# A change to a kernel

A Trainium2 kernel in Tile. Each change is traced through the code before it is run; then its result is given, and at the end why.

## The inputs

From the reference program:

~~~python
D_MODEL = 1024
BATCH = 1
SEQ = 128
DEPTH = 2
DEC_BATCH = 1
DEC_SEQ = 1024
PAST_LEN = 128
GRID_W = 64
N_HEADS = 8
N_KV_HEADS = 2
HEAD_DIM = 64
ATTN_WIDTH = N_HEADS * HEAD_DIM
KV_WIDTH = N_KV_HEADS * HEAD_DIM
CONV_WIDTH = D_MODEL // 4
CONV_GROUPS = 4
CONV_KSIZE = 31
HYENA_WIDTH = D_MODEL // 4
HYENA_ORDER = 2
HYENA_SHORT = 3
HYENA_POS_BANDS = 16
HYENA_POS_DIM = 1 + 2 * HYENA_POS_BANDS
HYENA_FILTER_HIDDEN = 64
HYENA_MIN_DECAY = math.log(1e-2) / 1.5
HYENA_MAX_DECAY = math.log(1e-2) / 0.3
MIX_WIDTH = ATTN_WIDTH + CONV_WIDTH + HYENA_WIDTH
IN_WIDTH = ATTN_WIDTH + 2 * KV_WIDTH + 2 * CONV_WIDTH + (HYENA_ORDER + 1) * HYENA_WIDTH
IN_SPLITS = (ATTN_WIDTH, ATTN_WIDTH + KV_WIDTH, ATTN_WIDTH + 2 * KV_WIDTH,
             ATTN_WIDTH + 2 * KV_WIDTH + 2 * CONV_WIDTH)
FFN_DIM = 2816
FFN_KSIZE = 3
ROPE_BASE = 10000.0
NORM_EPS = 1e-6
Q_BLOCK = 128
kernel_name = "hybrid_conv_gqa_hyena_prefix_dit_step"
~~~

## The kernel

This version passes the check below. Parts that the changes do not touch are left out, as marked.

~~~python
import math
from contextlib import ExitStack
import numpy as np
import concourse.bass as bass
import concourse.tile as tile
from concourse import mybir
F32 = mybir.dt.float32
F32R = mybir.dt.float32r
AF = mybir.ActivationFunctionType
ALU = mybir.AluOpType
AX = mybir.AxisListType
DM = 1024
NP = 128
L = 1024
NT = NP + L
DEPTH = 2
EPS = 1e-6
SQH = math.sqrt(0.5)
SEG = [(0, 384), (384, 768), (768, 1152)]
PARTS = {0: [(0, 0, 128), (1, 128, 384)], 1: [(1, 384, 768)], 2: [(1, 768, 1152)]}
V_N1, V_N2, V_BMOD, V_QN, V_KN, V_CW, V_CB, V_GW, V_GB, V_PB = 0, 8, 16, 64, 65, 66, 128, 130, 132, 134
V_SW, V_SB, V_FW, V_FB, V_FN, NV = 136, 154, 160, 292, 336, 344
RESIDUES = [0, 4, 2, 6, 1, 5, 3, 7]
PAIRS = [(0, 4), (2, 6), (1, 3), (5, 7)]
MIX = [6, 7, 4, 5, 0, 1, 2, 3]
def _split(a):
    a = np.asarray(a, np.float64)
    m, e = np.frexp(a)
    hi = np.ldexp(np.round(m * 4096.0) / 4096.0, e)
    lo = a - hi
    m, e = np.frexp(lo)
    lo = np.ldexp(np.round(m * 4096.0) / 4096.0, e)
    return hi.astype(np.float32), lo.astype(np.float32)
def _constants():
# ... lines 35 to 43 left out
    def pack(mats, pairs):
        out = []
        for pr in pairs:
            h = [_split(m) for r in pr for m in mats[r]]
            out.append(np.concatenate([x[0] for x in h] + [x[1] for x in h], axis=1))
        return np.stack(out)
# ... lines 50 to 54 left out
        o.append(np.concatenate([x[0] for x in h] + [x[1] for x in h], axis=1))
# ... lines 56 to 60 left out
    z, win = [], []
    delta = np.abs(np.linspace(math.log(1e-2) / 1.5, math.log(1e-2) / 0.3, 256, dtype=np.float32))
    for n in (NP, L):
        t = np.linspace(0.0, 1.0, n, dtype=np.float32)[:, None]
        w = np.float32(2.0 * math.pi) * np.arange(n, dtype=np.float32)[:, None] / np.float32(n)
        b = np.linspace(1e-4, 15, 16, dtype=np.float32)[None, :]
        z.append(np.concatenate([t, np.cos(b * w), np.sin(-b * w)], axis=-1).T)
        win.append(np.exp(-t * delta[None, :]))
    c["ztab"] = np.concatenate(z, axis=1).astype(np.float32)
    ws = win[1].reshape(128, 8, 256)
    c["win"] = np.concatenate([ws, win[0][:, None, :]], axis=1).astype(np.float32).reshape(128, 9 * 256)
    inv_f = np.float32(10000.0) ** (-np.arange(0, 32, 2, dtype=np.float32) / np.float32(32))
    t = np.arange(L)
    cs = np.zeros((128, 2, L), np.float32)
    for d in range(64):
        pos = (t // 64 if d < 32 else t % 64).astype(np.float32)
        ang = pos * inv_f[d % 16]
        cs[d, 0] = cs[d + 64, 0] = np.cos(ang)
# ... lines 79 to 81 left out
    m = np.zeros((128, 260), np.float32)
# ... lines 83 to 88 left out
    c["cst"] = m
    return c
P3_PRIO, P4_PRIO, FIN_PRIO = (75, 45), (170, 140), (170, 120, 0)
SEGF = [(0, 386, 0, 386), (386, 770, 386, 770), (770, 1154, 770, 1152)]
P2_TAPS, TAPS_PRIO = 6, 300
SIDE_TAPS = 10
ORDER = [([10, 11, 12, 13, 14, 15, 0, 4, 5, 1, 8, 6, 9, 7, 2, 3], 9), ([10, 11, 12, 13, 14, 15, 0, 4, 5, 1, 8, 6, 9, 7, 2, 3], 9)]
MX_LAG = 1
def MX_NOW(j, half):
    return j == 0 and half == 0
class Kern:
    def __init__(self, ctx, tc, ins, outs, dbg=None):
        self.tc, self.nc, self.i, self.o = tc, tc.nc, ins, outs
        self.dbg = dbg or {}
        self.one = ctx.enter_context(tc.tile_pool(name="one", bufs=1))
        self.wp = ctx.enter_context(tc.tile_pool(name="wp", bufs=2))
        self.sm = ctx.enter_context(tc.tile_pool(name="sm", bufs=2))
        self.dp = ctx.enter_context(tc.tile_pool(name="dp", bufs=1, space=bass.MemoryType.DRAM))
        self.pa = ctx.enter_context(tc.tile_pool(name="pa", bufs=1, space=bass.MemoryType.PSUM))
        self.n = 0
        self.kept = {}
        self.wl_eng = tc.nc.gpsimd
        self.norm_pool = (2, 5)
    def uid(self):
        self.n += 1
        return self.n
    def ring(self, ctx, name, m, t, side=None):
        r = {}
        if m:
            r["m"] = self.pool(ctx, name + "m", m, side)
        r["t"] = self.psum(ctx, name + "t", t, side)
        return r
    def psum(self, ctx, name, bufs, side=None):
        return ctx.enter_context(self.tc.tile_pool(name=name, bufs=bufs, space=bass.MemoryType.PSUM, side=side, reuse_waits="tile"))
    def use(self, r):
        self.r = r
    def stream(self, gen, r):
        while True:
            old, self.r = self.r, r
            try:
                x = next(gen, Kern)
            finally:
                self.r = old
            if x is Kern:
                return
            yield x
    def pool(self, ctx, name, bufs, side=None):
        return ctx.enter_context(self.tc.tile_pool(name=name, bufs=bufs, side=side, reuse_waits="tile"))
    def M(self, name, dt=F32):
        return self.r["m"].tile([128, 512], dt, tag="m", name=name)
    def T(self, name):
        return self.r["t"].tile([128, 512], F32, tag="t", name=name)
    def N(self, name, tag, bufs, dt=F32):
        return (self.rp if tag == "rp" else self.np).tile([128, 384], dt, tag=tag, name=name, bufs=bufs)
    def A(self, name):
        return self.pa.tile([128, 512], F32, tag="t", name=name)
    def small(self, shape, name, dt=F32, bufs=2):
        return self.sm.tile(shape, dt, tag=name, name=name, bufs=bufs)
    def dram(self, shape, name):
        return self.dp.tile(shape, F32, name=name, tag=name)
    def dump(self, name, ap, off=None):
        if name in self.dbg:
            d = self.dbg[name]
            self.nc.sync.dma_start(d if off is None else off(d), ap)
    def act(self, out, in_, f=AF.Identity, **k):
        return self.nc.scalar.activation(out, in_, f, **k)
    def tt(self, out, a, b, op, eng=None):
        return (eng or self.nc.vector).tensor_tensor(out, a, b, op=op)
    def add(self, out, a, b, eng=None):
        return self.tt(out, a, b, ALU.add, eng)
    def sub(self, out, a, b, eng=None):
        return self.tt(out, a, b, ALU.subtract, eng)
    def mul(self, out, a, b, eng=None):
        return self.tt(out, a, b, ALU.mult, eng)
    def stt(self, out, a, s, b, op0, op1, eng=None):
        return (eng or self.nc.vector).scalar_tensor_tensor(out, a, s, b, op0=op0, op1=op1)
    def hilo(self, hi, lo, src, hi_eng="act", lo_eng=None):
        if hi_eng == "act":
            self.nc.scalar.copy(hi, src)
        else:
            hi_eng.tensor_copy(hi, src)
        self.tt(lo, src, hi.bitcast(F32), ALU.subtract, lo_eng)
    def mm(self, out, l, r, start, stop):
        self.nc.tensor.matmul(out, l, r, start=start, stop=stop)
    def mm3(self, out, lh, ll, rh, rl, start, stop):
        self.mm(out, lh, rh, start, False)
        self.mm(out, lh, rl, False, False)
        self.mm(out, ll, rh, False, stop)
    def tr(self, out, in_):
        n = in_.shape[0]
        self.nc.tensor.transpose(out, in_, self.ident[:n, :n])
    def const(self, out, name, k):
        if (name, k) in self.kept:
            self.nc.sync.dma_start(out.bitcast(F32), self.kept[name, k][:])
        else:
            self.nc.gpsimd.dma_start(out, self.i[name][k])
            d = self.kept[name, k] = self.dram(list(out.shape), f"{name}{k}r")
            self.nc.sync.dma_start(d[:], out.bitcast(F32))
    def wload(self, src):
        nc = self.nc
        raw = self.wp.tile([128, 512], F32, tag="wr", name="wraw", bufs=2)
        wh = self.wp.tile([128, 512], F32R, tag="wh", name="whi", bufs=4)
        wl = self.wp.tile([128, 512], F32R, tag="wl", name="wlo", bufs=4)
        nc.sync.dma_start(raw[:], src)
        self.hilo(wh[:], wl[:], raw[:], lo_eng=self.wl_eng)
        return wh, wl
    def wqueue(self, srcs, ahead=2, prio=0):
        q, got, pos = list(srcs), [], [0]
        def get(more=ahead):
            k = pos[0]
            pos[0] += 1
            while len(got) < min(len(q), k + 1 + more):
                with self.tc.high_priority(offset=prio):
                    got.append(self.wload(q[len(got)]))
            w, got[k] = got[k], None
            return w
        return get
    def dense(self, w, xh, xl, name, by_seg=False, order=range(8), segs=SEG, tick=None):
        ts = [self.T(name) for _ in segs]
        def part(h, wh, wl, t, a, b):
            for k in range(4):
                n = 4 * h + k
                c = order[n]
                self.mm3(t[:, : b - a], wh[:, 128 * k : 128 * k + 128], wl[:, 128 * k : 128 * k + 128],
                         xh[c][:, a:b], xl[c][:, a:b], n == 0, n == 7)
# ... lines 214 to 218 left out
        else:
            for h in range(2):
                wp = w()
                for n, (t, (a, b)) in enumerate(zip(ts, segs)):
                    part(h, *wp, t, a, b)
                    if tick is not None:
                        tick(3 * h + n)
        return ts
    def setup(self):
        nc, i = self.nc, self.i
        cst = self.one.tile([128, 260], F32, name="cst")
        nc.sync.dma_start(cst[:], i["cst"])
        self.ident, self.blk, self.sel, self.inv1k = cst[:, :128], cst[:, 128:256], cst[:, 256:258], cst[:, 258:260]
        self.eps = self.one.tile([128, 2], F32, name="eps")
        nc.vector.memset(self.eps[:, 0:1], EPS)
        nc.vector.memset(self.eps[:, 1:2], 64 * EPS)
        cd = self.one.tile([128, 16], F32, name="cd")
        nc.sync.dma_start(cd[:], i["cond"])
        self.vec = []
        for l in range(DEPTH):
            v = self.one.tile([128, NV], F32, name=f"vec{l}")
            nc.sync.dma_start(v[:], i["vec"][l])
            self.vec.append(v)
        self.modT = [self.one.tile([128, 2, 48], F32, name=f"mod{l}") for l in range(DEPTH)]
        self.aff = [self.one.tile([128, 2, 2, 8], F32, name=f"aff{l}") for l in range(DEPTH)]
        self.cwh = [self.one.tile([128, 62], F32, name=f"cwh{l}") for l in range(DEPTH)]
        self.cws = [self.one.tile([128, 30], F32, name=f"cws{l}") for l in range(DEPTH)]
        self.gnh = [self.one.tile([128, 4], F32, name=f"gnh{l}") for l in range(DEPTH)]
        for l in range(DEPTH):
            nc.vector.tensor_scalar(self.cwh[l][:], self.vec[l][:, V_CW : V_CW + 62], 0.5, None, op0=ALU.mult)
            h = self.cwh[l][:].rearrange("p (c k) -> p c k", c=2)
            self.add(self.cws[l][:].rearrange("p (c k) -> p c k", c=2), h[:, :, 0:30:2], h[:, :, 1:31:2])
            nc.vector.tensor_scalar(self.gnh[l][:], self.vec[l][:, V_GW : V_GW + 4], 0.5, None, op0=ALU.mult)
        self.cpad = self.one.tile([128, 8, 32], F32, name="cpad")
        nc.gpsimd.memset(self.cpad[:], 0.0)
        self.act(self.cpad[:, :, 0:2], cd[:].rearrange("p (a b) -> p a b", a=8), AF.Silu)
        self.hidD = self.dram([128, NT], "hidD")
        self.khD = [self.dram([2, 4, 128, 1024], f"khD{l}") for l in range(DEPTH)]
        self.khP = [self.dram([2, 128, 512], f"khP{l}") for l in range(DEPTH)]
        self.xD = self.dram([128, 8, NT], "xD")
        self.g1D = self.dram([5, 128, 512], "g1D")
        self.g2D = self.dram([2, 128, 1153], "g2D")
        self.mixD = [self.dram([2, 8, 128, NT], f"mixD{l}") for l in range(DEPTH)]
        self.qD = self.dram([4, 2, 128, L], "qD")
        self.kD = self.dram([2, 128, NT], "kD")
        self.vD = self.dram([128, 8, 2, 64], "vD")
        self.qpD = self.dram([4, 128, 128], "qpD")
        self.kpD = self.dram([128, 128], "kpD")
        self.vpD = self.dram([128, 128], "vpD")
        self.uD = self.dram([2, 128, NT], "uD")
        self.cD = self.dram([2, 128, NT], "cD")
    def mod(self, l, b, wm, n):
        nc, m = self.nc, None
        for k0 in range(0, 8, n):
            ws = []
            for k in range(k0, k0 + n):
                w = wm.tile([128, 2048], F32, tag="wm", name="wmod")
# ... lines 276 to 282 left out
            if m is None:
                m = wm.tile([128, 512], F32, tag="modm", name="modm", bufs=1)
# ... lines 285 to 301 left out
        yield
    def rms_acc(self, acc, c, x, seg, eng=None):
        a, b = seg
        self.rms_add(acc[:, a:b], x[:, a:b], c == 0, eng)
    def rms_add(self, acc, x, first, eng):
        if first:
            self.act(acc, x, AF.Square)
        else:
            m = self.M("sq")[:, : x.shape[-1]]
            self.act(m, x, AF.Square)
            self.add(acc, acc, m, eng)
    def rms_of(self, acc, seg):
        nc = self.nc
        a, b = seg
        t = self.A("rms")
        for j in range(3):
            self.mm(t[:, 2 * j : 2 * j + 2], acc[:, a + 128 * j : a + 128 * j + 128], self.inv1k, True, True)
        sd = self.small([128, 3], "sd")
        self.act(sd[:], t[:, 0:6].rearrange("p (a b) -> p a b", b=2)[:, :, 0], AF.Sqrt, bias=self.eps[:, 0:1])
        rr = self.small([128, 3], "rr")
        nc.vector.reciprocal(rr[:], sd[:])
        return rr
    def rms_rows(self, rr):
        R = self.A("rmsb")
        for j in range(3):
            self.mm(R[:, 128 * j : 128 * j + 128], rr[:, j : j + 1].to_broadcast([128, 128]), self.ident, True, True)
        m = self.N("rms", "nsq", 3)
        self.nc.scalar.copy(m[:], R[:, :384])
        return m
    def norm_seg(self, l, which, x, rr, hh, hl, s):
        nc, sh, g = self.nc, 0 if which == 0 else 24, self.nc.gpsimd
        a, b = SEG[s]
        R = self.rms_rows(rr)
        for c in range(8):
            y, xc = self.N("nt", "nw", 4), x(c, a, b)
            hi, lo = hh[c][:, a:b], hl[c][:, a:b]
            AB = [(u - a, v - a, self.aff[l][:, which, cond, c : c + 1], self.modT[l][:, cond, sh + c : sh + c + 1]) for cond, u, v in PARTS[s]]
# ... lines 339 to 348 left out
    def normed_dense2(self, l, which, x, hh, hl, w, name, prio):
        ws = [[w(0), w(0)] for _ in range(2)]
        def part(h, n, t, s):
            a, b = SEG[s]
            for k in range(4):
                for n_, t_ in zip(n, t):
                    wh, wl = ws[n_][h]
                    self.mm3(t_[:, : b - a], wh[:, 128 * k : 128 * k + 128], wl[:, 128 * k : 128 * k + 128],
                             hh[4 * h + k][:, a:b], hl[4 * h + k][:, a:b], h + k == 0, h == 1 and k == 3)
        def norm(s, rr):
            self.norm_seg(l, which, x, rr, hh, hl, s)
        with self.tc.high_priority(offset=prio[0]):
# ... lines 361 to 363 left out
        rr = self.rms_of(self.acc, SEG[1])
# ... lines 365 to 367 left out
        rr = self.rms_of(self.acc, SEG[2])
# ... lines 369 to 383 left out
    def sums64(self, xs, t=None, n0=0):
        t = self.A("s64") if t is None else t
        n = n0
        for x in xs:
            for j in range(0, x.shape[-1], 128):
                self.mm(t[:, 2 * n : 2 * n + 2], x[:, j : j + 128], self.sel, True, True)
                n += 1
        return t[:, : 2 * n].rearrange("p (n e) -> p n e", e=2)
    def bcast64(self, r, n0, n1, name):
        R = self.A(name)
        for j in range(n0, n1):
            for u in range(2):
                self.mm(R[64 * u : 64 * u + 64, 128 * (j - n0) : 128 * (j - n0) + 128],
                        r[:, j, u : u + 1].to_broadcast([128, 64]), self.ident, True, True)
        return R
    def sin(self, y, n):
        nc = self.nc
        MAG = 12582912.0
        c1 = 6.28125
        c2 = float(np.ldexp(np.round(np.ldexp(2 * math.pi - c1, 20)), -20))
        c3 = 2 * math.pi - c1 - c2
        nc.vector.tensor_scalar(n, y, 1.0 / (2 * math.pi), MAG, op0=ALU.mult, op1=ALU.add)
        nc.vector.tensor_scalar(n, n, MAG, None, op0=ALU.subtract)
        for c in (c1, c2, c3):
            self.stt(y, n, -c, y, ALU.mult, ALU.add)
        pi = 3.1415925
        nc.vector.tensor_scalar(y, y, pi, -pi, op0=ALU.min, op1=ALU.max)
        self.act(y, y, AF.Sin)
    def filter_mlp(self, fp):
        nc, i = self.nc, self.i
        z, n = fp.tile([128, NT], F32, tag="z", name="z"), fp.tile([128, 384], F32, tag="sn", name="sn")
        y = [fp.tile([128, NT], F32, tag="y0", name="y0"), z]
        hw = fp.tile([128, 259], F32, tag="hw", name="hw")
# ... lines 417 to 430 left out
    def filt_taps(self, l, o, r):
# ... lines 432 to 434 left out
        else:
            w = f.p.tile([128, 256], F32, tag="win", name="win", bufs=2)[:]
# ... lines 437 to 448 left out
        x = f.p.tile([128, 1024], F32R, tag="fe", name="eos", bufs=2)
        self.hilo(x[:, 0:512], x[:, 512:1024], eo[:])
        return x
    def filt_mat(self, p, r, bufs, keep=True):
        t = p.tile([128, 768], F32R, tag="fm", name="fmt", bufs=bufs)
        if keep:
            self.const(t[:], "dfte", r)
        else:
            self.nc.gpsimd.dma_start(t[:], self.i["dfte"][r])
        return t
    def filt(self, l, fp, eng=None, mats=None):
        nc = self.nc
        class f:
            p = fp
            hid = fp.tile([65, NT], F32, tag="fhid", name="fhid", bufs=1)
# ... lines 464 to 471 left out
        for o in range(2):
            f.w3[o] = fp.tile([65, 512], F32, tag="fw3", name="fw3", bufs=1)
# ... lines 474 to 477 left out
            f.hb[o] = fp.tile([1, 256], F32, tag="fhb", name="fhb", bufs=1)
# ... lines 479 to 482 left out
    def filt_one(self, l, o, eng):
        nc, f = self.nc, self.f
        xs = {}
        def two(name):
            t = f.p.tile([128, 1024], F32, tag="fb", name=name, bufs=7)
            return t[:, 0:512], t[:, 512:1024]
        def comp(r, c):
            x, mt = xs[r]
            t = self.T("fc")
            for half in range(2):
                m = c + half
                self.mm3(t[:, 256 * half : 256 * half + 256], mt[:, 128 * m : 128 * m + 128], mt[:, 384 + 128 * m : 512 + 128 * m],
                         x[:, 256 * half : 256 * half + 256], x[:, 512 + 256 * half : 768 + 256 * half], True, True)
            return t
        def load(r):
            xs[r] = (self.filt_taps(l, o, r), f.mats[r] if o == 0 and f.mats else self.filt_mat(f.p, r, 3 - l))
        def ahead(r):
            n = RESIDUES.index(r) + 1
            if n < 8:
                load(RESIDUES[n])
# ... lines 503 to 540 left out
        A, B = self.M("fA")[:], self.M("fB")[:]
        C, D = d1i, d3r
# ... lines 543 to 549 left out
        def v(x):
            return x.rearrange("p (c x) -> p c x", c=2)
        for n, (E, X, sc) in enumerate(((E0, O0, 1.0), (E2, O2, 1.0))):
            t = f.p.tile([128, 1024], F32, tag="fb", name="fK", bufs=7)
# ... lines 554 to 558 left out
        for n, sc in ((2, SQH), (3, -SQH)):
            t = f.p.tile([128, 1024], F32, tag="fb", name="fK", bufs=7)
# ... lines 561 to 566 left out
    def filt_prompt(self, l, o, eng=None):
        nc, f = self.nc, self.f
        x = self.filt_taps(l, o, 8)
        F = f.p.tile([128, 768], F32R, tag="fm", name="fmt", bufs=3 - l)
# ... lines 571 to 573 left out
        for half in range(2):
# ... lines 575 to 580 left out
    def H(self, name, dt=F32):
        return self.hy.tile([128, 1024], dt, tag="h", name=name)
    def short(self, l, m, ts):
        nc, v = self.nc, self.vec[l]
        raw = self.hs.tile([128, 1156], F32, tag="raw", name="raw", bufs=1)
# ... lines 586 to 592 left out
        z = self.hs.tile([128, 1156], F32, tag="zs", name="zs", bufs=3)
# ... lines 594 to 599 left out
    def to_tokens(self, zz, ra, rb):
        t = self.T("tok")
        for u, r in enumerate((ra, rb)):
            for c in range(2):
                self.tr(t[:, 256 * u + 128 * c : 256 * u + 128 * c + 128], zz[c][:, 129 + r : 1153 : 8])
        return t
    def to_tokens_p(self, zz):
        t = self.T("tokp")
        for c in range(2):
            self.tr(t[:, 128 * c : 128 * c + 128], zz[c][:, 0:128])
        return t
    def hy_v(self, zz):
        self.u = {}
        for q in (0, 2, 1, 3):
            t = self.to_tokens(zz, q, q + 4)
            x = self.H("u", F32R)
            self.hilo(x[:, 0:512], x[:, 512:1024], t[:])
            for n, r in enumerate((q, q + 4)):
                self.u[r] = (x[:, 256 * n : 256 * n + 256], x[:, 512 + 256 * n : 768 + 256 * n])
        t = self.to_tokens_p(zz)
        self.up = self.hq.tile([128, 512], F32R, tag="up", name="up", bufs=1)
        self.hilo(self.up[:, 0:256], self.up[:, 256:512], t[:, 0:256])
    def hy_g1(self, zz):
        nc = self.nc
        t = self.to_tokens_p(zz)
        g = self.M("g1")
        nc.scalar.copy(g[:, :256], t[:, :256])
        nc.sync.dma_start(self.g1D[4, :, :256], g[:, :256])
        for n, (ra, rb) in enumerate(PAIRS):
            t = self.to_tokens(zz, ra, rb)
            g = self.M("g1")
            nc.scalar.copy(g[:], t[:])
            nc.sync.dma_start(self.g1D[n], g[:])
            yield
    def load_g1(self, n):
        g = self.hq.tile([128, 512], F32, tag="g1", name="g1l", bufs=1)
        w = 512 if n < 4 else 256
        self.nc.sync.dma_start(g[:, :w], self.g1D[n, :, :w])
        return g[:, :w]
    def hy_prompt(self, l, o):
        nc = self.nc
        FG = self.hq.tile([128, 1024], F32R, tag="fm", name="pmat", bufs=2)
        for n in range(2):
            self.const(FG[:, 512 * n : 512 * n + 512], "dftp", n)
        F, G = FG[:, 0:512], FG[:, 512:1024]
        X = self.T("xp")
# ... lines 646 to 648 left out
        K = self.hq.tile([128, 1024], F32, tag="kh", name="khatp", bufs=2)
# ... lines 650 to 652 left out
        def v(x):
            return x.rearrange("p (c x) -> p c x", c=2)
        K = v(K[:, :512])
# ... lines 656 to 667 left out
    def hy_conv(self, l, o, mid):
        nc = self.nc
        eng = nc.gpsimd
        def v2(x):
            return x.rearrange("p (c x) -> p c x", c=2)
        def sw(x):
            return v2(x)[:, ::-1, :]
        def v4(t):
            return t[:].rearrange("p (n x) -> p n x", n=4)
        def two(name):
            t = self.H(name)
            return t[:, 0:512], t[:, 512:1024]
        def part(F, n, r):
            t = self.T("ft")
            uh, ul = self.u[r]
            for c in range(2):
                j = 128 * (2 * n + c)
                self.mm3(t[:, 256 * c : 256 * c + 256], F[:, j : j + 128], F[:, 512 + j : 640 + j], uh, ul, True, True)
            return t
        def sd(q):
            F = self.hq.tile([128, 1024], F32R, tag="fm", name="fmat", bufs=2)
            self.const(F[:], "dftf", q)
            a = part(F, 0, q)
            m = self.M("ta")
            nc.scalar.copy(m[:], a[:])
            b = part(F, 1, q + 4)
            s, d = two("sd")
            self.add(s, m[:], b[:])
            self.sub(d, m[:], b[:])
            return s, d
# ... lines 698 to 714 left out
        A, C, B, D = (t[:, 256 * k : 256 * k + 256] for k in range(4))
# ... lines 716 to 719 left out
        J, K_ = two("jk")
# ... lines 721 to 725 left out
        Y = []
        for n in range(4):
            X = self.H("X")
# ... lines 729 to 739 left out
            K = self.hq.tile([128, 1024], F32, tag="kh", name="khat", bufs=2)
            nc.sync.dma_start(K[:], self.khD[l][o, n])
            def kb(c):
                return K[:, 512 * c : 512 * c + 512].unsqueeze(1).to_broadcast([128, 2, 512])
# ... lines 744 to 769 left out
        V, W = two("vw")
# ... lines 771 to 785 left out
        for n in range(4):
            Z = self.H("Z")
# ... lines 788 to 800 left out
            F = self.hq.tile([128, 1024], F32R, tag="fm", name="imat", bufs=2)
# ... lines 802 to 809 left out
    def hyena(self, l, za, zb):
# ... lines 811 to 813 left out
        def mid0():
            t = self.hy_prompt(l, 0)
            m = self.M("u2p")
            self.mul(m[:, 0:256], t[:, 0:256], self.load_g1(4))
            self.up = self.hq.tile([128, 512], F32R, tag="up", name="up", bufs=1)
            self.hilo(self.up[:, 0:256], self.up[:, 256:512], m[:, 0:256])
# ... lines 820 to 833 left out
        def mid1():
            for c in range(2):
                g = self.hs.tile([128, 1156], F32, tag="zs", name="g2", bufs=3)
                nc.sync.dma_start(g[:, :1153], self.g2D[c])
                g2.append(g)
                out.append(self.hs.tile([128, NT], F32, tag="zs" if c else "raw", name="hyo", bufs=3 if c else 1))
# ... lines 840 to 861 left out
        yield
    def mix_out(self, l, c, x, a, b):
        nc = self.nc
        for p in range(0, b - a, 512):
            n = min(512, b - a - p)
            h, lo = self.M("mh", F32R), self.M("ml", F32R)
            self.hilo(h[:, :n], lo[:, :n], x[:, p : p + n])
            nc.sync.dma_start(self.mixD[l][0, c, :, a + p : a + p + n], h[:, :n].bitcast(F32))
            nc.sync.dma_start(self.mixD[l][1, c, :, a + p : a + p + n], lo[:, :n].bitcast(F32))
        self.dump(f"mix{l}", x, lambda d: d[:, c, a:b])
# ... lines 872 to 884 left out
    def normed(self, l, ts, w, scale, eps, done, dst):
# ... lines 886 to 898 left out
        for s in range(3):
            R = self.bcast64(sd, 3 * s, 3 * s + 3, "nr")
# ... lines 901 to 905 left out
    def do_q(self, l, j, ts):
        return self.normed(l, ts, self.vec[l][:, V_QN : V_QN + 1], 1.0, self.eps[:, 1:2],
                           lambda x: self.nc.sync.dma_start(self.qpD[j], x), lambda p, a, b: self.qD[j, p, :, a:b])
    def do_k(self, l, ts):
        nc = self.nc
        def done(x):
            nc.sync.dma_start(self.kpD[:], x)
            nc.sync.dma_start(self.o["nk"][l], x)
        yield from self.normed(l, ts, self.vec[l][:, V_KN : V_KN + 1], 1.0 / 64, self.eps[:, 0:1], done, lambda p, a, b: self.kD[p, :, a:b])
        m, hi, lo = self.N("ck", "rp", 4), self.N("ckh", "rp", 4, F32R), self.N("ckl", "rp", 4, F32R)
        nc.sync.dma_start(m[:, :128], self.i["ckT"][l])
        self.hilo(hi[:, :128], lo[:, :128], m[:, :128])
        nc.sync.dma_start(self.kD[0, :, L:NT], hi[:, :128].bitcast(F32))
        nc.sync.dma_start(self.kD[1, :, L:NT], lo[:, :128].bitcast(F32))
# ... lines 920 to 943 left out
    def do_gate(self, ts):
        ms = []
        for t in ts:
            m = self.N("th", "nw", 4)
            self.act(m[:], t[:, :384], AF.Tanh, scale=0.5)
            ms.append(m)
        return ms
    def do_glu(self, l, c, th, ta):
        for s, (a, b) in enumerate(SEG):
            self.stt(th[s][:], th[s][:], 1.0, ta[s][:, :384], ALU.add, ALU.mult)
            self.nc.sync.dma_start(self.uD[c, :, a:b], th[s][:])
    def open_short(self):
        self.hctx = ExitStack()
        self.hs = self.pool(self.hctx, f"hs{self.uid()}", 1, "right")
    def phase1(self, l, x, pre):
        nc = self.nc
        with ExitStack() as ctx:
            with self.tc.high_priority(offset=P4_PRIO[0] + 40):
                self.np = self.pool(ctx, f"np{l}", 1)
                hp = self.pool(ctx, f"h{l}", 8)
                hh = [hp.tile([128, NT], F32R, tag="hh", name="hh") for _ in range(8)]
                hl = [hp.tile([128, NT], F32R, tag="hl", name="hl") for _ in range(8)]
# ... lines 966 to 974 left out
            def tick(n):
                next(post, None)
                if n % 3 < 2 and bg is not None:
                    next(bg, None)
            for k, m in enumerate(order):
# ... lines 980 to 985 left out
                if m == 11:
# ... lines 987 to 991 left out
                    self.cs = cp.tile([128, 2 * L], F32, tag="cs", name="cs")
# ... lines 993 to 1034 left out
    def open_attention(self, l):
        nc = self.nc
        self.actx = ctx = ExitStack()
        self.sp = self.psum(ctx, f"S{l}", 1, "right")
        kp = self.pool(ctx, f"kv{l}", 1, "right")
        self.K1, self.K2 = [], []
        for g in range(2):
            r = slice(64 * g, 64 * g + 64)
            t = kp.tile([128, NT], F32R, tag=f"ka{g}", name="k1")
            nc.gpsimd.dma_start(t[0:64, :].bitcast(F32), self.kD[0, r, :])
            nc.gpsimd.dma_start(t[64:128, :].bitcast(F32), self.kD[1, r, :])
            self.K1.append(t)
            t = kp.tile([66, NT], F32R, tag=f"kb{g}", name="k2")
            nc.gpsimd.memset(t[64:66, :].bitcast(F32), 1.0)
            nc.gpsimd.dma_start(t[0:64, :].bitcast(F32), self.kD[0, r, :])
            self.K2.append(t)
        self.qp = kp
        self.cp = self.pool(ctx, f"cv{l}", 1, "right")
    def phase2(self, l, mods):
        nc = self.nc
        with ExitStack() as ctx:
            tp = self.pool(ctx, f"tp{l}", 1)
            self.ap = self.pool(ctx, f"at{l}", 1)
            kp = self.pool(ctx, f"v{l}", 1)
            main = {"m": self.pool(ctx, f"g{l}", 5), "t": self.pa}
            side = {"m": self.pool(ctx, f"gc{l}", 3), "t": self.pa}
            self.use(main)
            wm = self.pool(ctx, f"wm{l}", 3)
            self.sq = self.psum(ctx, f"s{l}", 1)
            V = self.V = kp.tile([128, 18, 65], F32, tag="v", name="vt")
            nc.gpsimd.memset(V[:, :, 64:65], 1.0)
            nc.sync.dma_start(V[:, 0:16, 0:64], self.vD[:].rearrange("p a b e -> p (a b) e"))
            nc.sync.dma_start(V[:, 16:18, 0:64], self.i["cv"][l].rearrange("p (b e) -> p b e", b=2))
            bgs = [self.stream(self.prompt_attention(l, kp), side), self.stream(self.tapped_conv(l, tp, self.cp), side)]
            if mods is not None:
                bgs.append(self.stream(mods(wm), side))
# ... lines 1071 to 1075 left out
    def prompt_attention(self, l, kp):
        nc = self.nc
        KP = []
        for g in range(2):
            t = kp.tile([128, 128], F32, tag=f"kp{g}", name="kpt")
            for u in range(2):
                nc.sync.dma_start(t[64 * u : 64 * u + 64, :], self.kpD[64 * g : 64 * g + 64, :])
            KP.append(t)
        VP = kp.tile([128, 128], F32, tag="vp", name="vpt")
        nc.sync.dma_start(VP[:], self.vpD[:])
        for j in range(4):
            g = j // 2
            qp, P = self.M("qp"), self.M("pp")
            nc.sync.dma_start(qp[:, :128], self.qpD[j])
            rs = self.small([128, 2], "prs")
            for hd in range(2):
                r = slice(64 * hd, 64 * hd + 64)
                t = self.T("sp")
                self.mm(t[:, :128], qp[r, :128], KP[g][r, :], True, True)
                nb = self.small([128, 1], "pnb")
                nc.vector.tensor_reduce(nb[:], t[:, :128], op=ALU.max, axis=AX.X)
                nc.vector.tensor_scalar(nb[:], nb[:], -1.0, None, op0=ALU.mult)
                self.act(P[:, 128 * hd : 128 * hd + 128], t[:, :128], AF.Exp, bias=nb[:], accum_out=rs[:, hd : hd + 1])
            nc.vector.reciprocal(rs[:], rs[:])
            yield
            for hd in range(2):
                p = P[:, 128 * hd : 128 * hd + 128]
                nc.vector.tensor_scalar(p, p, rs[:, hd : hd + 1], None, op0=ALU.mult)
            t = self.T("ppt")
            for hd in range(2):
                self.tr(t[:, 128 * hd : 128 * hd + 128], P[:, 128 * hd : 128 * hd + 128])
            m = self.M("ppm")
            nc.scalar.copy(m[:, :256], t[:, :256])
            t = self.T("avp")
            for hd in range(2):
                self.mm(t[64 * hd : 64 * hd + 64, :128], VP[:, 64 * g : 64 * g + 64], m[:, 128 * hd : 128 * hd + 128], True, True)
            if self.dbg:
                x = self.M("dbg")
                nc.scalar.copy(x[:, :128], t[:, :128])
                t = x
            self.mix_out(l, j, t[:, :128], 0, 128)
            yield
    def maxes(self, j):
        nc, g, Q = self.nc, j // 2, []
        for u in range(2):
            r = slice(64 * u, 64 * u + 64)
            a = self.qp.tile([128, L], F32R, tag="q1", name="q1", bufs=4)
            b = self.qp.tile([66, L], F32R, tag="q2", name="q2", bufs=4)
# ... lines 1124 to 1129 left out
        def put(b, half, n):
            t = self.sp.tile([128, 512], F32, tag="S", name="mxt", bufs=3)
            for k in range(4):
                self.tr(t[0:2, 128 * k : 128 * k + 128], n[:, k, :].bitcast(F32))
            nc.scalar.copy(b[64:66, 512 * half : 512 * half + 512], t[0:2, :])
        for half in range(2):
            for a, b in Q:
                m3 = self.small([128, 4, 3], "mx3")
                for k in range(4):
                    i = 512 * half + 128 * k
                    for s in range(3):
                        S = self.sp.tile([128, 512], F32, tag="S", name="S", bufs=3)
                        self.mm(S[:, :384], a[:, i : i + 128], self.K1[g][:, 384 * s : 384 * s + 384], True, True)
                        nc.vector.tensor_reduce(m3[:, k, s : s + 1], S[:, :384], op=ALU.max, axis=AX.X)
                    if k == MX_LAG and tail:
                        put(*tail)
                        tail = None
                    if k == 3:
                        mx, n = self.small([128, 4], "mx"), self.small([128, 4, 2], "nmx", F32R)
                        nc.vector.tensor_reduce(mx[:], m3[:], op=ALU.max, axis=AX.X)
                        nc.vector.tensor_scalar(n[:, :, 0], mx[:], -1.0, None, op0=ALU.mult)
                        self.stt(n[:, :, 1], mx[:], -1.0, n[:, :, 0].bitcast(F32), ALU.mult, ALU.subtract)
                        tail = b, half, n
                        if MX_NOW(j, half):
                            put(*tail)
                            tail = None
# ... lines 1156 to 1159 left out
    def attention(self, l, bgs):
        nc, ap, K1, K2, V = self.nc, self.ap, self.K1, self.K2, self.V
        pend, acc, fins = [], {}, []
        def drain(n):
            while len(pend) > n:
                j, half, c, P = pend.pop(0)
                g = j // 2
                if c == 0:
                    acc[0] = [self.sq.tile([128, 512], F32, tag=f"av{u}", name="av") for u in range(2)]
                for u in range(2):
                    for k in range(4):
                        self.mm(acc[0][u][:, 65 * k : 65 * k + 65], P[:, 512 * u + 128 * k : 512 * u + 128 * k + 128], V[:, 2 * c + g, :],
                                c == 0 and k == 0, c == 8 and k == 3)
                if c == 8:
                    fins.append(self.finish(l, j, half, acc[0]))
        Q = self.first
        for j in range(4):
            g = j // 2
            cur, mg, nxt = Q, self.maxes(j + 1) if j < 3 else iter(()), None
            for half in range(2):
                for c in range(9):
                    S = self.sq.tile([128, 2, 512], F32, tag="st", name="st")
                    for k, (K, n) in enumerate(((K1[g], 128), (K2[g], 66))):
                        for u in range(2):
                            self.mm(S[:, u, :], K[:n, 128 * c : 128 * c + 128], cur[u][k][:n, 512 * half : 512 * half + 512], k == 0, k == 1)
                    P = ap.tile([128, 1024], F32, tag="p", name="p", bufs=4)
                    self.act(P[:], S[:].rearrange("p a b -> p (a b)"), AF.Exp)
                    nxt = next(mg, nxt)
                    pend.append((j, half, c, P))
                    drain(2)
                    for f in fins:
                        next(f, None)
                    for b in bgs:
                        for _ in range(3 if 9 * half + c + 18 * j > 40 else 1):
                            next(b, None)
            Q = nxt
            for Q in mg:
                pass
        drain(0)
        for f in fins:
            for _ in f:
                pass
    def finish(self, l, j, half, av):
        nc = self.nc
        O, rr = self.M("av"), self.small([128, 2, 4, 1], "rs")
        o = O[:].rearrange("p (k u e) -> p u k e", k=4, u=2)
        for u in range(2):
            a = av[u][:, 0:260].rearrange("p (k e) -> p k e", e=65)
            nc.vector.reciprocal(rr[:, u], a[:, :, 64:65])
            self.mul(o[:, u], a[:, :, 0:64], rr[:, u].to_broadcast([128, 4, 64]))
        yield
        t = self.T("avt")
        for k in range(4):
            self.tr(t[:, 128 * k : 128 * k + 128], O[:, 128 * k : 128 * k + 128])
        self.mix_out(l, j, t[:], 128 + 512 * half, 640 + 512 * half)
        yield
    def taps(self, l, tp):
        nc, v, w = self.nc, self.vec[l], self.cwh[l]
        n = 584
        for c in range(2):
            U = tp.tile([128, 1198], F32, tag="cu", name="cu", bufs=1)
            for p, q in ((0, 15), (143, 158), (1182, 1198)):
                nc.gpsimd.memset(U[:, p:q], 0.0)
            nc.sync.dma_start(U[:, 15:143], self.uD[c, :, 0:128])
            nc.sync.dma_start(U[:, 158:1182], self.uD[c, :, 128:NT])
            e, d = U[:].rearrange("p (m u) -> p u m", u=2)[:, 0, :], U[:].rearrange("p (m u) -> p u m", u=2)[:, 1, :]
            D = tp.tile([128, 598], F32, tag="cd2", name="cd2", bufs=1)
            O = tp.tile([128, 1168], F32, tag="ca", name="ca", bufs=1)
            y0, y1 = O[:].rearrange("p (m u) -> p u m", u=2)[:, 0, :], O[:].rearrange("p (m u) -> p u m", u=2)[:, 1, :]
            h = w[:, 31 * c : 31 * c + 31]
            def low():
                return self.tc.high_priority(offset=-TAPS_PRIO)
            with low():
                self.sub(D[:], e[:, 1:599], d[:, 0:598])
                self.sub(e[:, 0:599], e[:, 0:599], d[:, 0:599])
            yield
            Z = None
            for k in range(16 - SIDE_TAPS, 16):
                y = tp.tile([128, n], F32, tag="cz" if Z is None else "cy", name="cz", bufs=1 if Z is None else 2)
                self.act(y[:], e[:, k : k + n], AF.Copy, scale=h[:, 2 * k : 2 * k + 1])
                if Z is None:
                    Z = y
                else:
                    self.add(Z[:], Z[:], y[:], nc.gpsimd)
            for k in range(16):
                with low():
                    s = h[:, 30:31] if k == 15 else self.cws[l][:, 15 * c + k : 15 * c + k + 1]
                    if k == 0:
                        nc.vector.tensor_scalar(y0, d[:, 0:n], s, v[:, V_CB + c : V_CB + c + 1], op0=ALU.mult, op1=ALU.add)
                    else:
                        self.stt(y0, d[:, k : k + n], s, y0, ALU.mult, ALU.add)
                yield
            for k in range(15):
                with low():
                    self.stt(y1, D[:, k : k + n], h[:, 2 * k + 1 : 2 * k + 2], y1 if k else y0, ALU.mult, ALU.add)
                yield
            for k in range(16 - SIDE_TAPS):
                with low():
                    self.stt(y0, e[:, k : k + n], h[:, 2 * k : 2 * k + 1], y0, ALU.mult, ALU.add)
                yield
            if Z is not None:
                self.add(y0, y0, Z[:])
            nc.sync.dma_start(self.cD[c, :, 0:128], O[:, 0:128])
            nc.sync.dma_start(self.cD[c, :, 128:NT], O[:, 143:1167])
        yield
    def tapped_conv(self, l, tp, cp):
        for n, _ in enumerate(self.taps(l, tp)):
            if n % P2_TAPS == 0:
                yield
        yield from self.conv(l, cp)
    def conv(self, l, cp):
        nc, v, h = self.nc, self.vec[l], self.gnh[l]
        def tile(name, tag, bufs=2, dt=F32):
            return cp.tile([128, 384], dt, tag=tag, name=name, bufs=bufs)
# ... lines 1274 to 1292 left out
        for s, (a, b) in enumerate(SEG):
            xs = []
            for c in range(2):
                d, q, n = ds[2 * s + c], tile("csq", "csq"), 6 * s + 3 * c
                R = self.bcast64(sd, n, n + 3, "cr")
# ... lines 1298 to 1313 left out
    def phase3(self, l, bgf):
# ... lines 1315 to 1317 left out
        x = self.x = [xp.tile([128, NT], F32, tag=f"x{c}", name="xt") for c in range(8)]
        self.acc = xp.tile([128, NT], F32, tag="acc", name="acc")
        with ExitStack() as ctx:
# ... lines 1321 to 1323 left out
            for c in (3, 6, 7, 4, 5, 0, 1, 2):
                mp = self.pool(ctx, f"mix{l}{c}", 1, "right")
                mh[c], ml[c] = (mp.tile([128, NT], F32R, tag=t, name=t) for t in ("mh", "ml"))
# ... lines 1327 to 1346 left out
    def free_x(self):
        self.xs.close()
    def phase4(self, l):
        nc, v, x = self.nc, self.vec[l], self.x
        with ExitStack() as ctx:
            with self.tc.high_priority(offset=P3_PRIO[0] + 40):
                self.np = self.pool(ctx, f"np4{l}", 1)
                hp = self.pool(ctx, f"f{l}", 8)
                hh = [hp.tile([128, NT], F32R, tag="hh", name="hh") for _ in range(8)]
                hl = [hp.tile([128, NT], F32R, tag="hl", name="hl") for _ in range(8)]
# ... lines 1357 to 1359 left out
            pd = [fp.tile([128, 1156], F32, tag=f"pd{k}", name="pd") for k in range(2)]
# ... lines 1361 to 1375 left out
            for kind, c in order:
                if kind == "u":
                    last, us = c == 21, []
                    g = [fp.tile([128, 1154], F32R, tag=t, name=t, bufs=3) for t in ("gh", "gl")]
                    for n, m in enumerate((c + 22, c)):
                        u = fp.tile([128, 1154], F32, tag="u", name="fu", bufs=3)
# ... lines 1382 to 1402 left out
    def up_in(self, p, ts, segs):
        for t, (a, b) in zip(ts, segs):
            for u, v, o in ((a, min(b, 128), 1), (max(a, 128), b, 2)):
                if u < v:
                    self.nc.scalar.copy(p[:, u + o : v + o], t[:, u - a : v - a])
    def up_out(self, l, m, n, p, us, a, b, g):
        v, f = self.vec[l], V_FW + 3 * m
        u = us[n][:, a:b]
        self.act(u, p[:, a + 1 : b + 1], AF.Identity, scale=v[:, f + 1 : f + 2], bias=v[:, V_FB + m : V_FB + m + 1])
        self.stt(u, p[:, a:b], v[:, f : f + 1], u, ALU.mult, ALU.add)
        self.stt(u, p[:, a + 2 : b + 2], v[:, f + 2 : f + 3], u, ALU.mult, ALU.add)
        if n == 0:
            self.act(u, u, AF.Silu)
        else:
            y = us[0][:, a:b]
            self.mul(y, y, u)
            self.hilo(g[0][:, a:b], g[1][:, a:b], y)
    def down(self, l, w, k, segs, gg, last):
        x = self.x
        for mm in range(2):
# ... lines 1423 to 1439 left out
    def final(self):
        v = self.vec[0]
        with ExitStack() as ctx:
            with self.tc.high_priority(offset=FIN_PRIO[0] + 40):
                self.np = self.pool(ctx, "npf", 1)
            for s, (a, b) in enumerate(SEG):
                with self.tc.high_priority(offset=FIN_PRIO[s]):
                    rr = self.rms_of(self.acc, (a, b))
                with self.tc.high_priority(offset=FIN_PRIO[s] - 30 if s < 2 else 0):
                    R = self.rms_rows(rr)
# ... lines 1450 to 1459 left out
    def run(self):
        nc = self.nc
        self.setup()
        def x0(c, a, b):
            m = self.N("x0", "rp", 4)
            nc.sync.dma_start(m[:, : b - a], self.i["xT"][:, c, a:b])
            return m[:, : b - a]
# ... lines 1467 to 1470 left out
        self.acc = fp.tile([128, NT], F32, tag="acc", name="acc")
        with ExitStack() as ctx:
# ... lines 1473 to 1476 left out
            mats["win"] = dp.tile([128, 9 * 256], F32, tag="win", name="wins")
# ... lines 1478 to 1482 left out
            def sums(c, segs):
                for a, b in segs:
                    t = xr.tile([128, 384], F32, tag="x", name="xr")
                    nc.sync.dma_start(t[:], self.i["xT"][:, c, a:b])
                    self.rms_add(self.acc[:, a:b], t[:], c == 0, nc.gpsimd)
# ... lines 1488 to 1496 left out
        def mods0(wm):
            for l, b in ((0, 1), (0, 2), (1, 0)):
                yield from self.mod(l, b, wm, 2)
        def mods1(wm):
            for b in (1, 2):
                yield from self.mod(1, b, wm, 2)
# ... lines 1503 to 1514 left out
    def cols(v):
        return v.reshape(-1, 128).T
# ... lines 1517 to 1537 left out
    def pieces(w, m):
        return w.reshape(DEPTH, 2, 4, 128, m, 128).transpose(0, 4, 1, 3, 2, 5).reshape(DEPTH, m, 2, 128, 512)
# ... lines 1540 to 1557 left out
_OUTS = {"y": (128, 8, NT), "nk": (DEPTH, 128, 128), "nv": (DEPTH, 128, 128)}
def _unpack(r):
    y = r["y"].transpose(2, 1, 0).reshape(NT, DM)
    nk = r["nk"].reshape(DEPTH, 2, 64, 128).transpose(0, 3, 1, 2)[None]
    nv = r["nv"].reshape(DEPTH, 2, 64, 128).transpose(0, 3, 1, 2)[None]
    f = np.ascontiguousarray
    return f(y[None, :NP]), f(y[None, NP:]), f(nk), f(nv)
def build(tc, ins, outs, dbg=None):
    with ExitStack() as ctx:
        Kern(ctx, tc, ins, outs, dbg).run()
def kernel(**inputs):
    import concourse.bacc as _bacc
    import concourse.tile as _tile
    from concourse.bass_utils import run_bass_kernel_spmd as _run
    arrays = {f"in_{k}": v for k, v in _pack(inputs).items()}
    nc = _bacc.Bacc("TRN2", target_bir_lowering=False, num_devices=1)
    ins = {k[3:]: nc.dram_tensor(k, v.shape, F32, kind="ExternalInput").ap() for k, v in arrays.items()}
    outs = {k: nc.dram_tensor(f"out_{k}", s, F32, kind="ExternalOutput").ap() for k, s in _OUTS.items()}
    with _tile.TileContext(nc, schedule_with_timeline_sim=True) as tc:
        build(tc, ins, outs)
    r = _run(nc, [arrays], core_ids=[0])
    return _unpack({k: r.results[0][f"out_{k}"] for k in _OUTS})
~~~

## The check

Each version is built for the chip and then run in the instruction-level simulator with its race detector on. The run must end, and the outputs must be finite and agree with the reference within bounds. A version can fail by a data race, a semaphore race, a deadlock, NaN or inf, wrong values, a read of memory that it has not written, or a refusal by the build. The simulator fills memory that was never written with NaN and refuses most reads of bytes that still belong to an earlier tile. Tile gives a tile its slot at its first write; tiles of one tag take their slots in the order in which the code first writes them, while other ready work may be reordered; a deadlock over slots is found when the kernel is built.

## Change 1, to the kernel above

~~~diff
--- before.py
+++ after.py
@@ -79,13 +79,15 @@
         s = np.sin(ang)
         cs[d, 1] = cs[d + 64, 1] = -s if d % 32 < 16 else s
     c["rope"] = cs.reshape(128, 2 * L)
-    m = np.zeros((128, 260), np.float32)
+    m = np.zeros((128, 262), np.float32)
     m[:, :128] = np.eye(128)
     m[:64, 128:192] = 1.0 / 64
     m[64:, 192:256] = 1.0 / 64
     m[:64, 256] = 1.0
     m[64:, 257] = 1.0
     m[:, 258:260] = 1.0 / DM
+    m[0:128:64, 260] = 1.0
+    m[32:128:64, 261] = 1.0
     c["cst"] = m
     return c
 P3_PRIO, P4_PRIO, FIN_PRIO = (75, 45), (170, 140), (170, 120, 0)
@@ -226,9 +228,12 @@
         return ts
     def setup(self):
         nc, i = self.nc, self.i
-        cst = self.one.tile([128, 260], F32, name="cst")
+        cst = self.one.tile([128, 262], F32, name="cst")
         nc.sync.dma_start(cst[:], i["cst"])
         self.ident, self.blk, self.sel, self.inv1k = cst[:, :128], cst[:, 128:256], cst[:, 256:258], cst[:, 258:260]
+        self.sel4 = cst[:, 260:262]
+        self.ones = self.one.tile([128, 32], F32, name="ones")
+        nc.gpsimd.memset(self.ones[:], 1.0)
         self.eps = self.one.tile([128, 2], F32, name="eps")
         nc.vector.memset(self.eps[:, 0:1], EPS)
         nc.vector.memset(self.eps[:, 1:2], 64 * EPS)
@@ -1061,10 +1066,9 @@
             self.use(main)
             wm = self.pool(ctx, f"wm{l}", 3)
             self.sq = self.psum(ctx, f"s{l}", 1)
-            V = self.V = kp.tile([128, 18, 65], F32, tag="v", name="vt")
-            nc.gpsimd.memset(V[:, :, 64:65], 1.0)
-            nc.sync.dma_start(V[:, 0:16, 0:64], self.vD[:].rearrange("p a b e -> p (a b) e"))
-            nc.sync.dma_start(V[:, 16:18, 0:64], self.i["cv"][l].rearrange("p (b e) -> p b e", b=2))
+            V = self.V = kp.tile([128, 18, 64], F32, tag="v", name="vt")
+            nc.sync.dma_start(V[:, 0:16, :], self.vD[:].rearrange("p a b e -> p (a b) e"))
+            nc.sync.dma_start(V[:, 16:18, :], self.i["cv"][l].rearrange("p (b e) -> p b e", b=2))
             bgs = [self.stream(self.prompt_attention(l, kp), side), self.stream(self.tapped_conv(l, tp, self.cp), side)]
             if mods is not None:
                 bgs.append(self.stream(mods(wm), side))
@@ -1165,13 +1169,19 @@
                 j, half, c, P = pend.pop(0)
                 g = j // 2
                 if c == 0:
-                    acc[0] = [self.sq.tile([128, 512], F32, tag=f"av{u}", name="av") for u in range(2)]
+                    acc[0] = [self.sq.tile([128, 512], F32, tag=f"av{u}", name=n) for u, n in enumerate(("av", "avs"))]
+                o, sm = acc[0]
                 for u in range(2):
-                    for k in range(4):
-                        self.mm(acc[0][u][:, 65 * k : 65 * k + 65], P[:, 512 * u + 128 * k : 512 * u + 128 * k + 128], V[:, 2 * c + g, :],
-                                c == 0 and k == 0, c == 8 and k == 3)
+                    self.mm(o[64 * u : 64 * u + 64, :], V[:, 2 * c + g, :], P[:, 512 * u : 512 * u + 512], c == 0, c == 8)
+                if c % 2 == 0 and c < 8:
+                    acc[1] = P
+                else:
+                    for n, x in enumerate((acc[1], P) if c < 8 else (P,)):
+                        for u in range(2):
+                            r = 64 * n + 32 * u
+                            self.mm(sm[r : r + 32, :], self.ones[:], x[:, 512 * u : 512 * u + 512], c == 1, c == 8 if n == 0 else c == 7)
                 if c == 8:
-                    fins.append(self.finish(l, j, half, acc[0]))
+                    fins.append(self.finish(l, j, half, acc[0], j == 3 and half == 1))
         Q = self.first
         for j in range(4):
             g = j // 2
@@ -1182,7 +1192,7 @@
                     for k, (K, n) in enumerate(((K1[g], 128), (K2[g], 66))):
                         for u in range(2):
                             self.mm(S[:, u, :], K[:n, 128 * c : 128 * c + 128], cur[u][k][:n, 512 * half : 512 * half + 512], k == 0, k == 1)
-                    P = ap.tile([128, 1024], F32, tag="p", name="p", bufs=4)
+                    P = ap.tile([128, 1024], F32, tag="p", name="p", bufs=5)
                     self.act(P[:], S[:].rearrange("p a b -> p (a b)"), AF.Exp)
                     nxt = next(mg, nxt)
                     pend.append((j, half, c, P))
@@ -1199,19 +1209,36 @@
         for f in fins:
             for _ in f:
                 pass
-    def finish(self, l, j, half, av):
-        nc = self.nc
-        O, rr = self.M("av"), self.small([128, 2, 4, 1], "rs")
-        o = O[:].rearrange("p (k u e) -> p u k e", k=4, u=2)
-        for u in range(2):
-            a = av[u][:, 0:260].rearrange("p (k e) -> p k e", e=65)
-            nc.vector.reciprocal(rr[:, u], a[:, :, 64:65])
-            self.mul(o[:, u], a[:, :, 0:64], rr[:, u].to_broadcast([128, 4, 64]))
-        yield
-        t = self.T("avt")
-        for k in range(4):
-            self.tr(t[:, 128 * k : 128 * k + 128], O[:, 128 * k : 128 * k + 128])
-        self.mix_out(l, j, t[:], 128 + 512 * half, 640 + 512 * half)
+    def finish(self, l, j, half, av, last):
+        nc = self.nc
+        O, S = self.M("av"), self.M("sums")
+        nc.scalar.copy(O[:], av[0][:])
+        nc.scalar.copy(S[:], av[1][:])
+        if last:
+            t = self.T("rs")
+            for k in range(4):
+                self.mm(t[:, 2 * k : 2 * k + 2], S[:, 128 * k : 128 * k + 128], self.sel4, True, True)
+            rr = self.small([128, 4, 2], "rs")
+            nc.vector.reciprocal(rr[:], t[:, 0:8].rearrange("p (k u) -> p k u", u=2))
+            R = self.bcast64(rr, 0, 4, "orr")
+        else:
+            d, e = self.dram([2, 2, 512], f"sums{l}{j}{half}"), self.dram([2, 512], f"sumr{l}{j}{half}")
+            nc.sync.dma_start(d[:].rearrange("a u x -> (a u) x"), S[0:128:32, :])
+            n = self.small([128, 2, 8], "ns")
+            for a in range(2):
+                nc.sync.dma_start(n[:, a], d[a].rearrange("u (p e) -> (u p) e", e=8))
+            yield
+            yield
+            self.add(n[:, 0], n[:, 0], n[:, 1])
+            nc.vector.reciprocal(n[:, 0], n[:, 0])
+            nc.sync.dma_start(e[:].rearrange("u (p e) -> (u p) e", e=8), n[:, 0])
+            R = self.M("orr")
+            for u in range(2):
+                nc.sync.dma_start(R[64 * u : 64 * u + 64, :], e[u : u + 1, :].to_broadcast([64, 512]))
+            yield
+            yield
+        self.mul(O[:], O[:], R[:])
+        self.mix_out(l, j, O, 128 + 512 * half, 640 + 512 * half)
         yield
     def taps(self, l, tp):
         nc, v, w = self.nc, self.vec[l], self.cwh[l]
~~~

### Trace

1. The hunks in order.
 - `_constants`: `cst` grows to 262 columns. Column 260 holds ones in rows 0 and 64, column 261 in rows 32 and 96.
 - `setup`: tile `cst` is `[128, 262]`; `self.sel4` is a view; `self.ones` is `[128, 32]`, filled by gpsimd.
 - `phase2`: `V` becomes `[128, 18, 64]` without the ones column.
 - `drain`: tag `av0` holds the transposed output, `av1` holds sums by 32-row quadrant; `acc[1]` keeps an even-chunk P; `finish` gets `last`.
 - `attention`: tag `p` has 5 buffers.
 - `finish`: the transpose is gone; new are M tiles `sums` and `orr`, DRAM tiles `sums…` and `sumr…`, small tile `ns`, and a matmul path for the last call.

2. Constants and V. The source array and tile `cst` both have 262 columns, so one DMA fills `sel4`. `ones` is memset over all 32 columns. The two loads of V cover blocks 0:16 and 16:18 with all 64 columns; no byte is left unwritten. The dropped memset served column 64 only, and the new matmul reads `V[:, 2 * c + g, :]`, 64 wide. The block order (chunk, kv head) is unchanged.

3. Output matmul. Stationary V block `[128, 64]`, moving `P[:, 512u : 512u+512]`, output `o[64u : 64u+64, :]`, 512 fp32, which is 2048 bytes or one bank. Does the start for u=1 erase u=0? At c=0, u=0 starts on partitions 0-63, quadrants 0 and 1; u=1 starts on 64-127, quadrants 2 and 3. The Trainium skill's PSUM page puts the zero region at bank × quadrants written, so u=0 keeps its bits. c=1..7 accumulate and c=8 stops. The row is feature e of head u, the column the query.

4. Sum matmul by hand. c=0: `acc[1] = P0`, no matmul. c=1: n=0 uses P0 at rows 0 and 32, n=1 uses P1 at rows 64 and 96, all with start. Each output has 32 rows, exactly one quadrant, so the four groups do not share bits. c=2 stores; c=3 adds P2 and P3; c=5 and c=7 likewise, with stop for n=1 at c=7. c=8 takes the else branch with `(P,)`, n=0, stop at rows 0 and 32. Even chunks 0,2,4,6,8 and odd chunks 1,3,5,7 are each counted once. The output starts 0/32/64/96 are the column tile positions the Trainium skill's TensorE page allows; all use K=128, so no two row tiles meet in a bank.

5. P lifetime. Is a retained P overwritten? P of iteration i is popped at i+2. If even and below 8, its sum runs at i+3. With five slots its slot is wanted by the P of i+5, whose first write is in code after that read. A retained P therefore needs no later slot to be released. Iteration 17 of one j leaves c=7 and c=8 pending; they pop in the first two iterations of the next j, and c=8 is consumed directly. `drain(0)` consumes the final two. No slot cycle results.

6. av slots. At next-half iteration c=1, old c=8 pops and `finish` is appended; `for f in fins: next(f, None)` runs in the same iteration and emits both ACT copies. The new c=0 pops one iteration later and first writes `av0`; `avs` is first written another iteration later. Tile orders those writes after the copies. `sm` is read over 128 partitions × 512 columns, and step 4 wrote all four quadrants, so no stale part is read.

7. Normal finish. `S[0:128:32, :]` gives rows 0,32,64,96, shape `[4, 512]`; dim 0 alone moves partitions, as the DMA needs. Destination rows (a,u) are 00,01,10,11, matching 64n+32u with a=n. Reading `d[a]`: `u (p e) -> (u p) e` with e=8 has p=64 and strides 512 = 64·8, so the merge is valid; shape `[128, 8]` fits `n[:, a]`. The add joins even and odd sums, both inputs starting in quadrant 0. The reciprocal goes to `e` by the same map. Then `R[64u : 64u+64, :]` reads row u with a repeated source, which is legal, and the two DMAs fill all 128 rows. Head and query match O.

8. Ordering through DRAM. Do the readers of `d` and `e` race with their writers? Both are pool tiles with their own tag per l, j, half, so the write-to-read dependency is tracked and given a semaphore; the yields only space the issue. Nothing depends on queue order.

9. Ring `m`, 5 slots. A call writes O, S, R, then mh and ml: five. The segments run in iterations 1 to 6 after its creation, while calls are nine iterations apart, so O of the next call comes after ml of the previous one. The bgs use `side`. Tile `ns` has two buffers and one live user. No tile is wanted while all five are held by an unfinished call.

10. Last finish. `t` column pair k is S block k transposed times `sel4`: column 0 sums rows 0 and 64 (u=0), column 1 rows 32 and 96 (u=1). The reciprocal's view `[128, 4, 2]` matches `rr`. `bcast64(rr, 0, 4, …)` gives `R[64u+e, 128k+q] = rr[q, k, u]`, with 4·128 = 512 columns filled. `t` and `R` share the single slot of `pa` tag `t`: t's last read is the reciprocal, which precedes R's first write, and there is no yield between. The multiply has one PSUM input, on VectorE.

11. `mix_out` now receives tile O rather than an AP; it slices `x[:, p : p + n]`, which a tile supports. `dump` does nothing with an empty dbg. Both hilo operands are SBUF and start in partition 0. The removed transpose and PSUM tile take only their own tracked waits with them.

12. Space. PSUM: av0, av1, two for st, three for S, one for pa = 8 banks, as before. SBUF in phase 2, with slots padded to 32 bytes, gains 4096 bytes from P, loses 96 from V, and gains 128 from constants and 128 from `ns`. The pools' total cannot be formed, since parts of `phase1` and `conv` are left out.

13. Weighing. Other users of `self.V` in left-out lines are not visible. The riskiest new access is the interleaved start of four sum groups in one bank; it closes on `r = 64 * n + 32 * u` with 32 rows each. The next is the retained P, closed by `bufs=5`. The forecast is a pass, with the unseen SBUF margin as the main residual doubt.

Verdict before the run: it passes the check (chance of passing: 84 in 100).

### Result

The version produced NaN or inf.

~~~text
NonfiniteError: mixD0_109 has 65536 nan elements, 44.44444444444444%
~~~

## Trying a fix

The view of `mixD0` in the message holds 65536 / 0.4444 = 147456 = 128 × 1152 elements, one head pair over NT. 65536 = 128 × 512 fits one whole `half` of one `j`. Only j=3 has halves on different routes: half 0 goes through DRAM, half 1 through the `if last:` branch, which change 1 added. That branch is therefore likely at fault. It contracts all 128 rows of `S` with `self.sel4`, where the DRAM route reads four rows. `bcast64` then multiplies every `rr` of a block by `ident`. The printed lines do not show the first bad value. The repair must give half 1 its reciprocals without these contractions; the DRAM route already does that.

~~~diff
--- before.py
+++ after.py
@@ -1182,5 +1182,5 @@
                             self.mm(sm[r : r + 32, :], self.ones[:], x[:, 512 * u : 512 * u + 512], c == 1, c == 8 if n == 0 else c == 7)
                 if c == 8:
-                    fins.append(self.finish(l, j, half, acc[0], j == 3 and half == 1))
+                    fins.append(self.finish(l, j, half, acc[0]))
         Q = self.first
         for j in range(4):
@@ -1210,32 +1210,24 @@
             for _ in f:
                 pass
-    def finish(self, l, j, half, av, last):
+    def finish(self, l, j, half, av):
         nc = self.nc
         O, S = self.M("av"), self.M("sums")
         nc.scalar.copy(O[:], av[0][:])
         nc.scalar.copy(S[:], av[1][:])
-        if last:
-            t = self.T("rs")
-            for k in range(4):
-                self.mm(t[:, 2 * k : 2 * k + 2], S[:, 128 * k : 128 * k + 128], self.sel4, True, True)
-            rr = self.small([128, 4, 2], "rs")
-            nc.vector.reciprocal(rr[:], t[:, 0:8].rearrange("p (k u) -> p k u", u=2))
-            R = self.bcast64(rr, 0, 4, "orr")
-        else:
-            d, e = self.dram([2, 2, 512], f"sums{l}{j}{half}"), self.dram([2, 512], f"sumr{l}{j}{half}")
-            nc.sync.dma_start(d[:].rearrange("a u x -> (a u) x"), S[0:128:32, :])
-            n = self.small([128, 2, 8], "ns")
-            for a in range(2):
-                nc.sync.dma_start(n[:, a], d[a].rearrange("u (p e) -> (u p) e", e=8))
-            yield
-            yield
-            self.add(n[:, 0], n[:, 0], n[:, 1])
-            nc.vector.reciprocal(n[:, 0], n[:, 0])
-            nc.sync.dma_start(e[:].rearrange("u (p e) -> (u p) e", e=8), n[:, 0])
-            R = self.M("orr")
-            for u in range(2):
-                nc.sync.dma_start(R[64 * u : 64 * u + 64, :], e[u : u + 1, :].to_broadcast([64, 512]))
-            yield
-            yield
+        d, e = self.dram([2, 2, 512], f"sums{l}{j}{half}"), self.dram([2, 512], f"sumr{l}{j}{half}")
+        nc.sync.dma_start(d[:].rearrange("a u x -> (a u) x"), S[0:128:32, :])
+        n = self.small([128, 2, 8], "ns")
+        for a in range(2):
+            nc.sync.dma_start(n[:, a], d[a].rearrange("u (p e) -> (u p) e", e=8))
+        yield
+        yield
+        self.add(n[:, 0], n[:, 0], n[:, 1])
+        nc.vector.reciprocal(n[:, 0], n[:, 0])
+        nc.sync.dma_start(e[:].rearrange("u (p e) -> (u p) e", e=8), n[:, 0])
+        R = self.M("orr")
+        for u in range(2):
+            nc.sync.dma_start(R[64 * u : 64 * u + 64, :], e[u : u + 1, :].to_broadcast([64, 512]))
+        yield
+        yield
         self.mul(O[:], O[:], R[:])
         self.mix_out(l, j, O, 128 + 512 * half, 640 + 512 * half)
~~~

All eight calls of `finish` now take the DRAM route, and the last loop over `fins` runs the final one to its end. It needs O, S, R, mh and ml, which are the five slots of ring `m`, and one more pair of DRAM tiles. No PSUM tile is added. The doubt is the diagnosis: if the NaN belongs to the DRAM route or to the sums themselves, it will remain and show again. Chance of passing: 50 in 100.

The patched version produced NaN or inf.

~~~text
NonfiniteError: mixD0_109 has 65536 nan elements, 44.44444444444444%
~~~

### A second try, on top of the first

The first cause was wrong: the last call of `finish` now takes the DRAM route and the count is unchanged. The view is 128 × 1152, and 65536 also equals 64 × 1024, one head of a pair over both halves. That fits a fault in what head u=1 alone uses. Its sums sit at `r = 64 * n + 32 * u`, rows 32 and 96, while head 0 has 0 and 64. Every printed matmul of the passing kernel that splits its output by partition starts it at 0 or 64. So the outputs from 32 or 96, or the way of those rows through `S[0:128:32, :]`, `n` and `e`, are likely what spoils it. The failing read alone does not separate these. The repair must give head 1 sums from a start already in use: 64 columns of ones at `64 * u`, as for `o`. Each row of its head then holds the sum, and neither parity rows nor DRAM are needed.

~~~diff
--- before.py
+++ after.py
@@ -233,5 +233,5 @@
         self.ident, self.blk, self.sel, self.inv1k = cst[:, :128], cst[:, 128:256], cst[:, 256:258], cst[:, 258:260]
         self.sel4 = cst[:, 260:262]
-        self.ones = self.one.tile([128, 32], F32, name="ones")
+        self.ones = self.one.tile([128, 64], F32, name="ones")
         nc.gpsimd.memset(self.ones[:], 1.0)
         self.eps = self.one.tile([128, 2], F32, name="eps")
@@ -1174,11 +1174,6 @@
                 for u in range(2):
                     self.mm(o[64 * u : 64 * u + 64, :], V[:, 2 * c + g, :], P[:, 512 * u : 512 * u + 512], c == 0, c == 8)
-                if c % 2 == 0 and c < 8:
-                    acc[1] = P
-                else:
-                    for n, x in enumerate((acc[1], P) if c < 8 else (P,)):
-                        for u in range(2):
-                            r = 64 * n + 32 * u
-                            self.mm(sm[r : r + 32, :], self.ones[:], x[:, 512 * u : 512 * u + 512], c == 1, c == 8 if n == 0 else c == 7)
+                for u in range(2):
+                    self.mm(sm[64 * u : 64 * u + 64, :], self.ones[:], P[:, 512 * u : 512 * u + 512], c == 0, c == 8)
                 if c == 8:
                     fins.append(self.finish(l, j, half, acc[0]))
@@ -1212,21 +1207,7 @@
     def finish(self, l, j, half, av):
         nc = self.nc
-        O, S = self.M("av"), self.M("sums")
+        O, R = self.M("av"), self.M("orr")
         nc.scalar.copy(O[:], av[0][:])
-        nc.scalar.copy(S[:], av[1][:])
-        d, e = self.dram([2, 2, 512], f"sums{l}{j}{half}"), self.dram([2, 512], f"sumr{l}{j}{half}")
-        nc.sync.dma_start(d[:].rearrange("a u x -> (a u) x"), S[0:128:32, :])
-        n = self.small([128, 2, 8], "ns")
-        for a in range(2):
-            nc.sync.dma_start(n[:, a], d[a].rearrange("u (p e) -> (u p) e", e=8))
-        yield
-        yield
-        self.add(n[:, 0], n[:, 0], n[:, 1])
-        nc.vector.reciprocal(n[:, 0], n[:, 0])
-        nc.sync.dma_start(e[:].rearrange("u (p e) -> (u p) e", e=8), n[:, 0])
-        R = self.M("orr")
-        for u in range(2):
-            nc.sync.dma_start(R[64 * u : 64 * u + 64, :], e[u : u + 1, :].to_broadcast([64, 512]))
-        yield
+        nc.vector.reciprocal(R[:], av[1][:])
         yield
         self.mul(O[:], O[:], R[:])
~~~

Output and sums now share one form: nine accumulating matmuls per head at starts 0 and 64, 64 rows each, so all 128 rows are written and every divisor is a full softmax sum. `finish` uses four `m` tiles of five, and both PSUM tiles are read before its first yield. `ones` gains 128 bytes and `ns` frees as many. If the NaN comes from `o` itself, which keeps its form, it will stay. Chance of passing: 66 in 100.

The patched version passed the check.

The pass shows that no chunk is lost; it does not bear out either cause, and the patched version was not run on a chip. It cures by removing the loop, and gives up quadrant sums, the DRAM route and the last matmul path. "The repair must give head 1 sums from a start already in use" is false: the half that was never stored accounts for every element that the message counts, so nothing in it speaks against rows 32 and 96. "The repair must give half 1 its reciprocals without these contractions" is false too: the `if last:` branch never ran. "All eight calls of `finish`": seven per layer existed, so "the last call of `finish` now takes the DRAM route" is false as well. `sel4` is now unused.

## Why change 1 failed

The change's loop `for n, x in enumerate(...)` sits inside `def drain(n)` and rebinds the limit that `while len(pend) > n` tests. This is Python scoping, visible in the code.

An odd chunk leaves n at 1, chunk 8 leaves it at 0. Each half ends its nine iterations with chunks 7 and 8 pending. After the last one `drain(0)` pops chunk 7, n becomes 1, one entry remains, and the loop stops. Chunk 8 of j=3, half=1 is never popped, so `fins.append(...)` is skipped and no `mix_out` stores that half.

The first try kept the loop, so the message stayed. The second deleted it and left n alone; the sums' starts were not the fault. Before the change `drain` bound only j, half, c, P, g, u and k.

A chip would run the same program without these stores and consume whatever DRAM held there.

The trace in hindsight. Step 5 is the step that failed: "`drain(0)` consumes the final two". It assumed that n stayed as passed, though step 4 itself walked n through 0 and 1. Testing the loop condition once after chunk 7 would have exposed it. The comprehension's `for u, n in enumerate(("av", "avs"))` has its own scope and is harmless.

Step 5 is also wrong that P is always popped at i+2 and that chunks 7 and 8 pop in two iterations: at a later half's start both pop in the first. Step 6's "At next-half iteration c=1, old c=8 pops", "The new c=0 pops one iteration later" and "`avs` is first written another iteration later" are false for the failing version. The old chunk 8 pops at iteration c=0 and chunk 0 in the same call, so the new `av0` is written in code before the old one's copies; `avs` follows three iterations later, at c=3. No message reports that order as a fault. In the patched version the first two of these quoted statements hold, and `avs` is first written together with `av0`.

Step 4's count of every chunk once, and its stop at c=8, fail for j=3, half=1. Step 3's "c=8 stops" fails there too. Step 10 examined the last `finish`, which is never created; so did the first try.

To carry over. When a change adds a loop or an assignment inside a function, check that the name it binds is not one whose old value the function still reads, such as a parameter that an enclosing `while` tests. For a queue, run the final draining call by hand to see that it empties.
